# A change to a kernel

A Trainium2 kernel in raw Bass. Each change is traced through the code before it is run; then its result is given, and at the end why.

## The inputs

From the reference program:

~~~python
D_MODEL = 1024
BATCH = 1
SEQ = 256
DEPTH = 2
CONV_WIDTH = D_MODEL // 2
CONV_GROUPS = 8
CONV_KERNEL = 31
N_HEADS = 8
HEAD_DIM = 64
N_KV_HEADS = 2
GQA = N_HEADS // N_KV_HEADS
ATTN_WIDTH = N_HEADS * HEAD_DIM
KV_WIDTH = N_KV_HEADS * HEAD_DIM
MIX_WIDTH = CONV_WIDTH + ATTN_WIDTH
N_BRANCH = 3
IN_WIDTH = 2 * CONV_WIDTH + ATTN_WIDTH + 6 * KV_WIDTH + N_HEADS * N_BRANCH
CMP_BLOCK = 32
CMP_STRIDE = 16
CMP_HIDDEN = 256
SEL_BLOCK = 64
SEL_TOPK = 8
WINDOW = 512
Q_BLOCK = 128
FORCE_BONUS = 1e4
NEG_INF = -1e30
D_FF = 2816
N_EXPERTS = 8
TOP_K = 2
D_FF_EXPERT = 3584
N_DENSE = (DEPTH + 1) // 2
N_MOE = DEPTH // 2
EPS = 1e-6
kernel_name = "hymba_conformer_nsa_moe_block"
_drawn_inputs = setup_inputs
def setup_inputs(seed: int = 0) -> dict:
    key = jax.random.key(seed)
    ks = jax.random.split(key, 32)
    def nrm(k, shape, scale):
        return jax.random.normal(k, shape, jnp.float32) * scale
    L, Dh = DEPTH, HEAD_DIM
    return {
        "x": nrm(ks[0], (BATCH, SEQ, D_MODEL), 1.0),
        "attn_norm_g": 1.0 + nrm(ks[1], (L, D_MODEL), 0.02),
        "w_in": nrm(ks[2], (L, D_MODEL, IN_WIDTH), D_MODEL ** -0.5),
        "conv_dw_w": nrm(ks[3], (L, CONV_KERNEL, CONV_WIDTH), CONV_KERNEL ** -0.5),
        "conv_dw_b": nrm(ks[4], (L, CONV_WIDTH), 0.02),
        "conv_ln_g": 1.0 + nrm(ks[5], (L, CONV_WIDTH), 0.02),
        "conv_ln_b": nrm(ks[6], (L, CONV_WIDTH), 0.02),
        "q_norm_g": 1.0 + nrm(ks[7], (L, Dh), 0.02),
        "k_norm_g": 1.0 + nrm(ks[8], (L, N_BRANCH, Dh), 0.02),
        "cmp_pos_k": nrm(ks[9], (L, CMP_BLOCK, Dh), 0.1),
        "cmp_pos_v": nrm(ks[10], (L, CMP_BLOCK, Dh), 0.1),
        "cmp_k_w1": nrm(ks[11], (L, CMP_BLOCK * Dh, CMP_HIDDEN), (CMP_BLOCK * Dh) ** -0.5),
        "cmp_k_b1": nrm(ks[12], (L, CMP_HIDDEN), 0.02),
        "cmp_k_w2": nrm(ks[13], (L, CMP_HIDDEN, Dh), CMP_HIDDEN ** -0.5),
        "cmp_k_b2": nrm(ks[14], (L, Dh), 0.02),
        "cmp_v_w1": nrm(ks[15], (L, CMP_BLOCK * Dh, CMP_HIDDEN), (CMP_BLOCK * Dh) ** -0.5),
        "cmp_v_b1": nrm(ks[16], (L, CMP_HIDDEN), 0.02),
        "cmp_v_w2": nrm(ks[17], (L, CMP_HIDDEN, Dh), CMP_HIDDEN ** -0.5),
        "cmp_v_b2": nrm(ks[18], (L, Dh), 0.02),
        "w_out": nrm(ks[19], (L, MIX_WIDTH, D_MODEL), MIX_WIDTH ** -0.5),
        "ffn_norm_g": 1.0 + nrm(ks[20], (L, D_MODEL), 0.02),
        "dense_w1": nrm(ks[21], (N_DENSE, D_MODEL, D_FF), D_MODEL ** -0.5),
        "dense_w3": nrm(ks[22], (N_DENSE, D_MODEL, D_FF), D_MODEL ** -0.5),
        "dense_w2": nrm(ks[23], (N_DENSE, D_FF, D_MODEL), D_FF ** -0.5),
        "router_w": nrm(ks[24], (N_MOE, D_MODEL, N_EXPERTS), D_MODEL ** -0.5),
        "moe_w1": nrm(ks[25], (N_MOE, N_EXPERTS, D_MODEL, D_FF_EXPERT), D_MODEL ** -0.5),
        "moe_w3": nrm(ks[26], (N_MOE, N_EXPERTS, D_MODEL, D_FF_EXPERT), D_MODEL ** -0.5),
        "moe_w2": nrm(ks[27], (N_MOE, N_EXPERTS, D_FF_EXPERT, D_MODEL), D_FF_EXPERT ** -0.5),
    }
def setup_inputs(seed=0):
    import zlib
    import numpy as np
    out = dict(_drawn_inputs(seed))
    spreads = {}
    factors = {'q_norm_g': 2.689,
     'k_norm_g': 4.149,
     'cmp_pos_k': 3.113,
     'cmp_k_b1': 8.0,
     'cmp_k_b2': 6.557,
     'cmp_v_b1': 2.822,
     'cmp_v_b2': 3.737}
    for name, (base, spread) in spreads.items():
        noise = np.random.default_rng([zlib.crc32(name.encode()), seed]).standard_normal(out[name].shape)
        drawn = base * np.exp(spread * noise) if base else spread * noise
        out[name] = __import__('jax').numpy.asarray(drawn.astype(out[name].dtype))
    for name, factor in factors.items():
        out[name] = (out[name] * factor).astype(out[name].dtype)
    return out
~~~

## The kernel

This version passes the check below. Parts that the changes do not touch are left out, as marked.

~~~python
from contextlib import ExitStack
import concourse.bass as bass
from concourse import mybir
P = 128
BANK = 512
ALU = mybir.AluOpType
ACT = mybir.ActivationFunctionType
F32 = mybir.dt.float32
F32R = mybir.dt.float32r
I32 = mybir.dt.int32
AX_X = mybir.AxisListType.X
NEG = -1e30
EPS = 1e-6
def hymba_trunk(nc, x, w_in, cmp_k_w1, cmp_v_w1, w_out, dense_w1, dense_w3, dense_w2,
                moe_w1, moe_w3, moe_w2, small, rows, router, out):
    S, D = x.shape
    L = w_in.shape[0]
    CONV = w_out.shape[1] // 2
    HD, KV, G = 64, 2, 4
    H = KV * G
    TAPS = 31
    CMP_BLOCK, CMP_STRIDE = 32, 16
    NCMP = (S - CMP_BLOCK) // CMP_STRIDE + 1
    CPAD = 32
    MC = CPAD + NCMP
# ... lines 26 to 32 left out
    LP = CMP_BLOCK * HD // P
# ... lines 34 to 39 left out
    FCH = FE // BANK
    FB = BANK // P
# ... lines 42 to 45 left out
    col, at = {}, 0
    for name, n in sizes:
        col[name] = at
        at += n
    NSM = at
    assert small.shape[2] == NSM
    SLOTS, SLOT, PIECE, RAW, SPLIT = 4, 8 * BANK, 4 * BANK, 7, 3
    DG = 2 * P
    NDG = FD // DG
# ... lines 55 to 80 left out
    with ctx:
        def sb(name, shape, dt=F32):
            return ctx.enter_context(nc.sbuf_tensor(name, shape, dt))
        def sem(name):
            return ctx.enter_context(nc.semaphore(name))
# ... lines 86 to 95 left out
        par = sb("par", [P, L, NSM])
# ... lines 97 to 99 left out
        before = sb("before", [P, P])
# ... lines 101 to 131 left out
        mixT = attention_phase.enter_context(nc.sbuf_tensor("mixT", [P, KD, S], F32))
# ... lines 133 to 135 left out
        kcT = attention_phase.enter_context(nc.sbuf_tensor("kcT", [P, KV * CPAD], F32))
# ... lines 137 to 143 left out
        z_, qT_, kT_, pt_, u_, y_, sq_, sig_ = carve(
            [NT * ZA, G * S, 2 * S, 2 * 4 * BANK, CC * (PAD + S), CC * S, 2 * BANK, 2 * S])
# ... lines 146 to 163 left out
        probs_early = [spare(0, KV * BANK, 4112) for _ in range(2)]
        spare(2, 2 * LP * 2 * CPAD, 10256)
        blkT = pt_[:, 0:2 * LP * 2 * CPAD].rearrange("p (a l m) -> p a l m", a=2, l=LP)
        probsT_early = spare(2, KV * 2 * BANK, 10256).rearrange("p (b k n) -> p k b n", b=2, k=KV)
        probs_late = [spare(1 + 2 * (n // 2), KV * BANK, (0, 6160, 0, 12304)[1 + 2 * (n // 2)]) for n in range(4)]
        def chunk_part(at):
            return w_split[:, at:at + 2 * KD * P].rearrange("p (a k n) -> p a k n", a=2, k=KD)
        glu_hi = {1: chunk_part(2064), 2: chunk_part(4112)}
        glu_lo = {1: chunk_part(0), 2: chunk_part(6160)}
        z_hi = [w_split[:, at:at + 4 * BANK].rearrange("p (k n) -> p k n", k=4) for at in (2064, 4112)]
        z_lo = [w_split[:, at:at + 4 * BANK].rearrange("p (k n) -> p k n", k=4) for at in (0, 6160)]
        aT_hi, aT_lo = [w_split[:, at:at + KD * S].rearrange("p (k t) -> p k t", k=KD) for at in (8208, 10256)]
        hn_flat = hn[:].rearrange("p i d -> p (i d)")
        zdup = hn_flat[:, 0:NT * 4 * P].rearrange("p (i a e d) -> p i a e d", i=NT, a=4, e=2)
        qn = hn_flat[:, 0:NT * AW].rearrange("p (i g k d) -> p i g k d", i=NT, g=G, k=KV)
        kn = hn_flat[:, NT * AW:NT * AW + NT * 2 * P].rearrange("p (i b k d) -> p i b k d", i=NT, b=2, k=KV)
        probs = [a.rearrange("p (k n) -> p k n", k=KV) for a in probs_early + probs_late]
        free_hn = NT * AW + NT * 2 * P
        negmax, psumr, pscale = [
            hn_flat[:, free_hn + a * 48:free_hn + (a + 1) * 48].rearrange("p (u k g) -> p u k g", k=KV, g=G)
# ... lines 184 to 188 left out
        hT_hi, hT_lo = sb_d("hT_hi", [P, KD, S], F32R), sb_d("hT_lo", [P, KD, S], F32R)
        glu_hi[3], glu_lo[3] = [a[:].rearrange("p k t -> p (k t)").rearrange("p (h k n) -> p h k n", h=2, k=KD)
                                for a in (hT_hi, hT_lo)]
        dact_hi, dact_lo = sb_d("dact_hi", [P, 2, 2, S], F32R), sb_d("dact_lo", [P, 2, 2, S], F32R)
        dsg, dact = sb_d("dsg", [P, 2, 2 * S]), sb_d("dact", [P, 2, 2 * S])
# ... lines 194 to 202 left out
        selT = sb_e("selT", [P, S], F32R)
# ... lines 204 to 207 left out
        bank = [ctx.enter_context(nc.psum_tensor(f"bank{b}", [P, BANK], F32)) for b in range(8)]
        x_loaded, par_loaded = [sem(f"x{i}_loaded") for i in range(NT)], sem("par_loaded")
        glu_arrived = [sem(f"glu{h}_arrived") for h in range(2)]
        slot_arrived = [sem(f"slot{s}_arrived") for s in range(SLOTS)]
        piece_arrived = [sem(f"piece{s}_arrived") for s in range(RAW)]
        const_step, const_ready = sem("const_step"), sem("const_ready")
        pads_ready, mask_ready = sem("pads_ready"), sem("mask_ready")
        ss_ready, ms_ready, rms_ready, hn_ready = sem("ss_ready"), sem("ms_ready"), sem("rms_ready"), sem("hn_ready")
        hT_psum, hT_ready = sem("hT_psum"), sem("hT_ready")
# ... lines 217 to 222 stand in the diff
        blk_clear = sem("blk_clear")
        zdup_ready, zdup_psum, blk_ready = sem("zdup_ready"), sem("zdup_psum"), sem("blk_ready")
        hid_psum, hid_ready, hidT_psum, hidT_ready = sem("hid_psum"), sem("hid_ready"), sem("hidT_psum"), sem("hidT_ready")
        cmp_psum, vc_ready, kcn_ready, kcT_psum, kcT_ready = (
            sem("cmp_psum"), sem("vc_ready"), sem("kcn_ready"), sem("kcT_psum"), sem("kcT_ready"))
        stat_ready, rstat_ready, cstat_ready, rcstat_ready = (
            sem("stat_ready"), sem("rstat_ready"), sem("cstat_ready"), sem("rcstat_ready"))
# ... lines 230 to 264 left out
        def source(kind, l, c):
            if kind == "win":
                n = min(BANK, w_in.shape[2] - c * BANK)
                return w_in[l, :, c * BANK:c * BANK + n].rearrange("(k p) n -> p k n", p=P), KD, n
            if kind == "cmp":
                w = (cmp_k_w1, cmp_v_w1)[c]
                return w[l].rearrange("(k p) n -> p k n", p=P), LP, HID
# ... lines 272 to 277 left out
        def view(kind, l, c):
            _, k, n = source(kind, l, c)
            return slot(slot_of[kind, l, c])[:, 0:k * n].rearrange("p (k n) -> p k n", k=k)
# ... lines 281 to 285 left out
        def last_read(key):
# ... lines 287 to 289 left out
            return {"win": (glu_psum, CC * (l + 1)) if c < 2 else (z_psum, 6 * l + Z_COUNT[c - 2][1]),
# ... lines 291 to 305 left out
        def exp_count(l, n, kv=KV - 1):
            done = sum(KV * un[3] for un in units[:n])
            return l * sum(KV * un[3] for un in units) + done + (kv + 1) * units[n][3]
        def kv_count(l, n, kv=KV - 1):
            return KV * (NU * l + n) + kv + 1
        GLU_BANK = (0, 6, 7, 5)
        Z_COUNT, Z_BANK = ((5, 6), (1, 2), (3, 4)), ((0, 5), (2, 1), (4, 3))
        MEAN_BANK, VAR_BANK, DEV_BANK = (0, 1), (4, 6), (3, 1)
        ZDUP_BANK, HID_BANK, KC_BANK, CS_BANK = (6, 7), 2, 6, 7
# ... lines 315 to 317 left out
        PT_BANK = ((0, 7), (4, 5), (4, 6), (5, 6), (5, 6), (0, 7))
# ... lines 319 to 330 left out
        def _(sp):
# ... lines 332 to 334 left out
            for key in stream:
                if key in slot_of:
                    n = slot_of[key]
                    parts, dst, arrived = (2 * (n % SLOTS), 2 * (n % SLOTS) + 1), slot(n), slot_arrived[n % SLOTS]
                else:
                    t = piece_of[key]
                    parts, dst, arrived = (place(t),), raw(t), piece_arrived[t % RAW]
# ... lines 342 to 344 left out
                src, k, m = source(*key)
                dst = dst[:, 0:k * m].rearrange("p (k n) -> p k n", k=k)
                if key in halved:
                    sp.dma_start(dst[:, :, 0:S], src[:, :, 0:S]).then_inc(glu_arrived[0], 16)
                    if key[2] == 1:
                        for c in range(2):
                            sp.dma_start(view("win", key[1], c)[:, :, S:BANK],
                                         source("win", key[1], c)[0][:, :, S:BANK]).then_inc(glu_arrived[1], 16)
                else:
                    sp.dma_start(dst, src).then_inc(arrived, 16)
            def stream_expert(j, e, first):
# ... lines 356 to 358 left out
                for m, (kind, c, half) in enumerate(expert_stream):
# ... lines 360 to 365 left out
                    if kind == "e2":
                        src = w2[:, c * FB + 2 * half:c * FB + 2 * half + 2, :]
                        dst = raw(t).rearrange("p (k n) -> p k n", k=2)
                    else:
                        src = (w1 if kind == "e1" else w3)[:, 4 * half:4 * half + 4, c * BANK:(c + 1) * BANK]
                        dst = raw(t).rearrange("p (k n) -> p k n", k=4)
                    sp.dma_start(dst, src).then_inc(piece_arrived[t % RAW], 16)
# ... lines 373 to 387 left out
        def _(pl):
# ... lines 389 to 393 left out
            nc.gpsimd.memset(group_mean[:], 1.0 / HD).then_inc(const_step, 1)
# ... lines 395 to 400 left out
            pl.wait_ge(const_step, 10)
# ... lines 402 to 405 left out
            for m, fill in ((cmask, 0.0), (cneg, NEG)):
                nc.gpsimd.affine_select(out=m[:], in_=m[:], compare_op=ALU.is_ge, fill=fill,
                                        base=-(CMP_BLOCK - 1), pattern=[[P, NT], [-CMP_STRIDE, NCMP]],
# ... lines 409 to 411 left out
            for n, p0 in enumerate((0, HD)):
                pl.wait_ge(const_ready, 5 + n)
                blk = group_mean[p0:p0 + HD, HD - p0:2 * HD - p0]
                nc.gpsimd.memset(blk, 0.0).then_inc(const_ready, 1)
            pl.wait_ge(const_ready, 7)
# ... lines 417 to 419 left out
            for l in range(L):
                def norm(m):
                    for i in range(NT):
                        pl.wait_ge(ms_ready, NT * m + i + 1)
                        nc.gpsimd.tensor_tensor(rms[:, i:i + 1], ss[:, i:i + 1], minus_half[:, 0:1],
                                                ALU.pow).then_inc(rms_ready, 1)
                def squares(h):
                    pl.wait_ge(centred_ready, 2 * l + h + 1)
                    part = slice(2 * h, 2 * h + 2)
                    nc.gpsimd.tensor_tensor(u[:, part, PAD:], y[:, part, :], y[:, part, :],
                                            ALU.mult).then_inc(squares_ready, 1)
                def deviations(h):
                    pl.wait_ge(var_ready, 2 * l + h + 1)
                    c = slice(LN0 + 8 * h, LN0 + 8 * h + 8)
                    nc.gpsimd.tensor_tensor(rstat[:, c], stat[:, c], minus_half[:, 0:8], ALU.pow).then_inc(rvar_ready, 1)
                def qk_deviations(i):
                    pl.wait_ge(stat_ready, NT * l + i + 1)
                    nc.gpsimd.tensor_tensor(rstat[:, 12 * i:12 * i + 12], stat[:, 12 * i:12 * i + 12],
                                            minus_half[:, 0:12], ALU.pow).then_inc(rstat_ready, 1)
                def compressed_deviations():
                    pl.wait_ge(cstat_ready, l + 1)
                    nc.gpsimd.tensor_tensor(cstat[0:MC, 1:2], cstat[0:MC, 0:1], minus_half[0:MC, 0:1],
                                            ALU.pow).then_inc(rcstat_ready, 1)
                def weighted(n, kv):
                    i, b, h0, nh = units[n]
                    keys = (i + 1) * P
                    pl.wait_ge(scale_ready, kv_count(l, n, kv))
                    p3 = probs[n][:, kv, :].rearrange("p (h k) -> p h k", h=nh)
                    nc.gpsimd.tensor_tensor(p3, p3, pscale[:, n, kv, 0:nh].unsqueeze(2).to_broadcast([P, nh, keys]),
                                            ALU.mult).then_inc(p_ready, 1)
                if l > 0:
# ... lines 451 to 456 stand in the diff
                weighted(0, 0)
                squares(0)
                weighted(0, 1)
                weighted(1, 0)
                weighted(1, 1)
                deviations(0)
                weighted(2, 0)
                weighted(2, 1)
# ... lines 465 to 474 left out
        def _(sc):
            sc.dma_start(par[:], small.rearrange("l p n -> p l n")).then_inc(par_loaded, 16)
            sc.dma_start(rows_sb[0:33:32, :], rows[:, :]).then_inc(par_loaded, 16)
            sc.dma_start(router_sb[:], router.rearrange("(k p) e -> p k e", p=P)).then_inc(par_loaded, 16)
            def p_(l, name, i=0, n=1):
                return par[:, l, col[name] + i:col[name] + i + n]
            def square_sum(m, i, n):
# ... lines 482 to 485 left out
                part = slice(n * BANK, (n + 1) * BANK)
# ... lines 487 to 500 left out
            for l in range(L):
                square_sums(2 * l)
                if l == 0:
                    sc.wait_ge(par_loaded, 48)
                    for n in range(L):
                        nc.scalar.mul(q_gain[:, n:n + 1], p_(n, "q_g"), HD ** -0.5).then_inc(act_step, 1)
# ... lines 507 to 511 left out
                def z_high(c, part):
# ... lines 513 to 516 left out
                    wait_slot(sc, "win", l, 2 + c)
                    nc.scalar.copy(z_hi[part], view("win", l, 2 + c)[:, 4 * part:4 * part + 4, :]).then_inc(z_hi_ready, 1)
                def gate_of_glu(c):
# ... lines 520 to 522 left out
                    nc.scalar.activation(sig[:, c % 2, :], bank[GLU_BANK[c]][:, S:2 * S],
                                         ACT.Sigmoid).then_inc(sig_ready, 1)
                def doubled(i):
                    sc.wait_ge(z_ready, 6 * l + Z_COUNT[1][i])
                    src = z[:, i, KC0:KC0 + 4 * HD].rearrange("p (a d) -> p a d", a=4)
                    nc.scalar.copy(zdup[:, i], src.unsqueeze(2).to_broadcast([P, 4, 2, HD])).then_inc(zdup_ready, 1)
# ... lines 529 to 557 left out
                def evacuate_cpT(i):
                    sc.wait_ge(cpT_psum, NT * l + i + 1)
                    nc.scalar.copy(cpT[0:2 * CPAD, i, :], bank[CPT_BANK[i]][0:2 * CPAD, :]).then_inc(cpT_ready, 1)
                def evacuate_pT(n, kv):
                    i, b, h0, nh = units[n]
                    sc.wait_ge(pT_psum, kv_count(l, n, kv))
                    src = bank[PT_BANK[n][kv]][:]
                    if i == 0:
                        nc.scalar.copy(probsT_early[:, kv, b, :], src).then_inc(pT_ready, 1)
                    else:
                        nc.scalar.copy(probsT[:, kv, b, :, h0 * P:(h0 + nh) * P],
                                       src.rearrange("p (k n) -> p k n", k=2)).then_inc(pT_ready, 1)
# ... lines 570 to 581 left out
                def glu_high(c):
                    sc.wait_ge(glu_arrived[c // 2], 32 * (l + 1))
                    for half in range(2):
                        nc.scalar.copy(glu_hi[c][:, half], view("win", l, half)[:, :, c * P:(c + 1) * P]) \
                            .then_inc(glu_hi_ready, 1)
# ... lines 587 to 718 left out
            def pair_of_experts(pair, first=False, last=False):
                for q in range(3, 2 * QB):
                    gathered(pair, q)
                for h in range(PAIR):
                    j = pair, h
                    def used(kind, c, half=1):
                        sc.wait_ge(w_used, nth(j, XS, BASE + xplace[kind, c, half] + 1))
# ... lines 726 to 729 left out
                    for c in range(FCH):
# ... lines 731 to 742 left out
                        if c == 3:
                            sc.wait_ge(selT_psum, nth(j, 1, 1))
                            nc.scalar.copy(selT[:], bank[7][:, 0:S]).then_inc(selT_ready, 1)
                            nc.scalar.copy(slot_weight[:], bank[7][:, S:S + 1]).then_inc(selT_ready, 1)
# ... lines 747 to 771 left out
        def _(dv):
# ... lines 773 to 782 left out
            def mean_square(m, i):
                dv.wait_ge(ss_ready, NH * (NT * m + i + 1))
                V.tensor_scalar(ss[:, i:i + 1], half_ms[:, i, 0:1], half_ms[:, i, 1:2], EPS, ALU.add,
                                ALU.add).then_inc(ms_ready, 1)
# ... lines 787 to 807 left out
            def gained(m, i, h=None):
                l, ffn = divmod(m, 2)
                gain = p_(l, "ffn_g" if ffn else "attn_g", 0, KD)
                for h in range(2) if h is None else (h,):
                    q = 2 * i + h
                    dv.wait_ge(hT_psum, 4 * m + q + 1)
                    V.tensor_tensor(hT[:, 4 * h:4 * h + 4, i * P:(i + 1) * P],
                                    bank[TR_BANK[m % 2][q]][:].rearrange("p (k t) -> p k t", k=4),
                                    gain[:, 4 * h:4 * h + 4].unsqueeze(2).to_broadcast([P, 4, P]),
                                    ALU.mult).then_inc(hT_ready, 1)
            def add_to_x(b, i, n):
                part = x_sb[:, i, n * BANK:(n + 1) * BANK]
                return V.tensor_tensor(part, part, bank[b][:], ALU.add)
            def low_part(t, j=None):
                dv.wait_ge(w_hi_ready, nth(j, XS, t + 1))
                V.tensor_tensor(split_part(1, t), raw(t), split_part(0, t).bitcast(F32),
                                ALU.subtract).then_inc(w_lo_ready, 1)
            conv_n = [0]
            def eidx_less():
                V.tensor_scalar(eidx[:], eidx[:], -float(E), None, ALU.add).then_inc(eidx_ready, 1)
            for l in range(L):
                if l == 0:
                    normalise(0)
                def glu(c):
                    dv.wait_ge(sig_ready, CC * l + c + 1)
                    V.tensor_tensor(u[:, c, PAD:], bank[GLU_BANK[c]][:, 0:S], sig[:, c % 2, :], ALU.mult).then_inc(u_ready, 1)
                tap_of, last_step = [0] * CC, [0] * CC
                def next_tap(c):
                    tap = tap_of[c]
                    w = p_(l, "conv_w", c * TAPS + tap)
                    if tap == 0:
                        dv.wait_ge(u_ready, CC * l + c + 1)
                        V.tensor_scalar(y[:, c, :], u[:, c, 0:S], w, p_(l, "conv_b", c), ALU.mult,
                                        ALU.add).then_inc(conv_step, 1)
                    else:
                        dv.wait_ge(conv_step, last_step[c])
                        V.scalar_tensor_tensor(out=y[:, c, :], in0=u[:, c, tap:tap + S], scalar=w,
                                               in1=y[:, c, :], op0=ALU.mult, op1=ALU.add).then_inc(conv_step, 1)
# ... lines 846 to 852 left out
                def attention_low(i, h):
                    part = (slice(None), slice(4 * h, 4 * h + 4), slice(i * P, (i + 1) * P))
                    dv.wait_ge(aT_hi_ready, 4 * l + 2 * i + h + 1)
                    V.tensor_tensor(aT_lo[part], hT[part], aT_hi[part].bitcast(F32), ALU.subtract) \
                        .then_inc(aT_lo_ready, 1)
                def z_low(c, part):
                    dv.wait_ge(z_hi_ready, 4 * l + 2 * (1 - c) + part + 1)
                    V.tensor_tensor(z_lo[part], view("win", l, 2 + c)[:, 4 * part:4 * part + 4, :],
                                    z_hi[part].bitcast(F32), ALU.subtract).then_inc(z_lo_ready, 1)
                def glu_low(c):
                    for half in range(2):
                        dv.wait_ge(glu_hi_ready, 6 * l + 2 * (c - 1) + half + 1)
                        V.tensor_tensor(glu_lo[c][:, half], view("win", l, half)[:, :, c * P:(c + 1) * P],
                                        glu_hi[c][:, half].bitcast(F32), ALU.subtract).then_inc(glu_lo_ready, 1)
# ... lines 867 to 882 stand in the diff
                                         zsq[:, i, :].rearrange("p (h d) -> p h d", d=HD), AX_X, ALU.add))
                    V.tensor_scalar(stat[:, i * 12:(i + 1) * 12], stat[:, i * 12:(i + 1) * 12], 1.0 / HD, EPS,
                                    ALU.mult, ALU.add).then_inc(stat_ready, 1)
                def normalised_z(i):
                    dv.wait_ge(rstat_ready, NT * l + i + 1)
                    rs = rstat[:, i * 12:i * 12 + 8].rearrange("p (k g) -> p k g", k=KV)
                    for kv in range(KV):
                        V.tensor_tensor(qn[:, i, :, kv, :],
                                        z[:, i, kv * G * HD:(kv + 1) * G * HD].rearrange("p (g d) -> p g d", g=G),
                                        rs[:, kv, :].unsqueeze(2).to_broadcast([P, G, HD]),
                                        ALU.mult).then_inc(qkn_ready, 1)
                    for b, k0 in enumerate((KS0, KW0)):
                        V.tensor_tensor(kn[:, i, b], z[:, i, k0:k0 + P].rearrange("p (k d) -> p k d", k=KV),
                                        rstat[:, i * 12 + 8 + 2 * b:i * 12 + 10 + 2 * b].unsqueeze(2)
                                        .to_broadcast([P, KV, HD]), ALU.mult).then_inc(qkn_ready, 1)
                def compressed_keys():
                    dv.wait_ge(cmp_psum, l + 1)
                    V.tensor_copy(vc[0:MC, :], bank[KC_BANK][0:MC, HD:2 * HD]).then_inc(vc_ready, 1)
                    link(V.tensor_copy(kcn[0:MC, 0, :], bank[KC_BANK][0:MC, 0:HD]))
                    link(V.tensor_tensor(kcn[0:MC, 1, :], kcn[0:MC, 0, :], kcn[0:MC, 0, :], ALU.mult))
                    link(V.tensor_reduce(cstat[0:MC, 0:1], kcn[0:MC, 1, :], AX_X, ALU.add))
                    V.tensor_scalar(cstat[0:MC, 0:1], cstat[0:MC, 0:1], 1.0 / HD, EPS, ALU.mult, ALU.add) \
# ... lines 905 to 909 left out
                def finished_ck():
                    dv.wait_ge(kcT_psum, l + 1)
                    for kv in range(KV):
                        r, c = slice(kv * HD, (kv + 1) * HD), slice(kv * CPAD, kv * CPAD + NCMP)
                        o = slice(P + kv * CPAD, P + kv * CPAD + NCMP)
                        V.tensor_scalar(kcT[r, c], bank[KC_BANK][r, o], par[r, l, col["k_g"]:col["k_g"] + 1], None,
# ... lines 916 to 931 left out
                def centred(h):
                    dv.wait_ge(mean_psum, 2 * l + h + 1)
                    part = y[:, 2 * h:2 * h + 2, :]
                    V.tensor_tensor(part, part, bank[MEAN_BANK[h]][:].rearrange("p (c t) -> p c t", c=2),
                                    ALU.subtract).then_inc(centred_ready, 1)
                def variances(h):
                    dv.wait_ge(var_psum, 2 * l + h + 1)
                    V.tensor_scalar(stat[:, LN0 + 8 * h:LN0 + 8 * h + 8], bank[VAR_BANK[h]][:, 0:8], EPS, None,
                                    ALU.add).then_inc(var_ready, 1)
# ... lines 941 to 945 left out
                cpi = cp[:].rearrange("p i g k c -> p i (g k) c")[:, :, :, 0:NCMP]
                cflat = cp[:].rearrange("p i g k c -> p (i g k) c")[:, :, 0:NCMP]
                def compressed_scores():
                    dv.wait_ge(cs_psum, l + 1)
                    cps = bank[CS_BANK][:].rearrange("p (i h c) -> p i h c", i=NT, c=CPAD)[:, :, :, 0:NCMP]
                    link(V.tensor_tensor(cpi, cps, cneg[:].unsqueeze(2).to_broadcast([P, NT, H, NCMP]), ALU.add))
                    link(V.tensor_reduce(cmx[:], cflat, AX_X, ALU.max))
                    V.tensor_tensor(cflat, cflat, cmx[:].unsqueeze(2).to_broadcast([P, NT * H, NCMP]),
                                    ALU.subtract).then_inc(cs_ready, 1)
                def compressed_probs():
                    dv.wait_ge(cexp_ready, l + 1)
                    link(V.tensor_tensor(cpi, cpi, cmask[:].unsqueeze(2).to_broadcast([P, NT, H, NCMP]), ALU.mult))
                    link(V.tensor_reduce(csum[:], cflat, AX_X, ALU.add))
# ... lines 959 to 961 left out
                    for i in range(NT):
                        gv = gates[:, i, :].rearrange("p (k g b) -> p g k b", k=KV, g=G)[:, :, :, 0]
# ... lines 964 to 966 left out
                    V.tensor_tensor(cflat, cflat, crs[:].unsqueeze(2).to_broadcast([P, NT * H, NCMP]),
# ... lines 968 to 972 left out
                def split_low(i, h):
                    part = (slice(None), slice(4 * h, 4 * h + 4), slice(i * P, (i + 1) * P))
                    dv.wait_ge(hTs_hi, 2 * i + h + 1)
                    V.tensor_tensor(hT_lo[part], hT[part], hT_hi[part].bitcast(F32), ALU.subtract) \
                        .then_inc(hTs_ready, 1)
                attention_low(0, 0)
                attention_low(0, 1)
                attention_low(1, 0)
                attention_low(1, 1)
# ... lines 982 to 988 stand in the diff
                conv_taps(0, range(0, 2))
                z_low(1, 0)
                conv_taps(0, range(2, 6))
                z_low(1, 1)
                conv_taps(0, range(6, 7))
                glu(2)
                conv_taps(0, range(7, 9))
# ... lines 996 to 1145 left out
            V.tensor_tensor(r_(5), r_(1), r_(4), ALU.add).then_inc(chosen_ready, 1)
            V.tensor_tensor(rv[:, 2, :], rv[:, 1, :], rv[:, 0, :], ALU.subtract).then_inc(lse_ready, 1)
            def token_low(q):
                i, h = divmod(q, 2)
                dv.wait_ge(h_hi_ready, q + 1)
                V.tensor_tensor(h_lo[:, i, h * BANK:(h + 1) * BANK], bank[HBACK_BANK[q]][:],
                                h_hi[:, i, h * BANK:(h + 1) * BANK].bitcast(F32), ALU.subtract).then_inc(h_split, 1)
# ... lines 1153 to 1187 left out
            def scaled_low(j):
                dv.wait_ge(selT_ready, nth(j, 2, 0))
                for n in range(NH):
                    dv.wait_ge(ye_hi_ready, nth(j, NH, n + 1))
                    V.scalar_tensor_tensor(out=ye_lo[:, n * BANK:(n + 1) * BANK], in0=bank[5 + n][:],
                                           scalar=slot_weight[:, 0:1],
                                           in1=ye_hi[:, n * BANK:(n + 1) * BANK].bitcast(F32),
                                           op0=ALU.mult, op1=ALU.subtract).then_inc(ye_lo_ready, 1)
# ... lines 1196 to 1200 left out
            def pair_of_experts(pair, first=False, last=False):
                for h in range(PAIR):
                    j = pair, h
                    def used(kind, c, half=1):
                        dv.wait_ge(w_used, nth(j, XS, BASE + xplace[kind, c, half] + 1))
                    def actT_low(c):
                        dv.wait_ge(actT_hi_ready, nth(j, FCH, c + 1))
                        V.tensor_tensor(actT_lo[:, c % 2, :], bank[4][:], actT_hi[:, c % 2, :].bitcast(F32),
                                        ALU.subtract).then_inc(actT_ready, 1)
                    done = SPLIT if first and h == 0 else 0
                    for c in range(FCH):
# ... lines 1212 to 1226 left out
                        if c == 0 and not (first and h == 0):
# ... lines 1228 to 1247 left out
        def _(pe):
# ... lines 1249 to 1260 left out
            def product(dst, lhs, rhs, chunks, upper=None):
                for n, k in enumerate(chunks):
                    if upper and n == KD // 2:
                        pe.wait_ge(*upper)
                    last = T.matmul(dst, lhs(k), rhs(k), start=(n == 0), stop=(n == len(chunks) - 1))
                return last
            for l in range(L):
# ... lines 1268 to 1275 left out
                def z_product(c, i):
                    if i == 0:
                        wait_slot(pe, "win", l, 2 + c)
                    w, r = view("win", l, 2 + c), slice(i * P, (i + 1) * P)
                    dst = bank[Z_BANK[c][i]][:, 0:w.shape[2]]
                    if c == 2:
                        product(dst, lambda k: hT[:, k, r], lambda k: w[:, k, :], range(KD)).then_inc(z_psum, 1)
                        return
                    for part in range(2):
                        pe.wait_ge(z_lo_ready, 4 * l + 2 * (1 - c) + part + 1)
                        for k in range(4 * part, 4 * part + 4):
                            hi, lo = z_hi[part][:, k % 4, :], z_lo[part][:, k % 4, :]
                            T.matmul(dst, aT_hi[:, k, r], hi, start=(k == 0), stop=False)
                            T.matmul(dst, aT_hi[:, k, r], lo, start=False, stop=False)
                            last = T.matmul(dst, aT_lo[:, k, r], hi, start=False, stop=(k == KD - 1))
                    last.then_inc(z_psum, 1)
                def glu_product(c):
                    if c % 2 == 0:
                        pe.wait_ge(glu_arrived[c // 2], 32 * (l + 1))
                    if c == 1:
# ... lines 1296 to 1302 stand in the diff
                                T.matmul(dst, hi[:, k, :], aT_lo[:, k, :], start=False, stop=False)
                                last = T.matmul(dst, lo[:, k, :], aT_hi[:, k, :], start=False, stop=(k == KD - 1))
                        last.then_inc(glu_psum, 1)
                        return
                    for half in range(2):
                        w = view("win", l, half)
                        last = product(bank[GLU_BANK[c]][:, half * S:(half + 1) * S],
                                       lambda k: w[:, k, c * P:(c + 1) * P], lambda k: hT[:, k, :], range(KD),
                                       (hT_ready, 4 * (2 * l + 1)) if c == 0 and half == 0 else None)
                    last.then_inc(glu_psum, 1)
                def transpose_zdup(a):
                    for kv in range(KV):
                        for i in range(NT):
                            last = T.transpose(bank[ZDUP_BANK[a]][:, kv * S + i * P:kv * S + (i + 1) * P],
# ... lines 1317 to 1319 left out
                def compress():
                    rows_of = [bank[HID_BANK][a * HD:(a + 1) * HD, 0:HID] for a in range(2)]
                    w = [view("cmp", l, a) for a in range(2)]
                    for k in range(LP):
                        for a in range(2):
                            T.matmul(rows_of[a], blkT[:, a, k, :], w[a][:, k, :], start=(k == 0), stop=False)
                    for a in range(2):
                        last = T.matmul(rows_of[a], ones[r0:r0 + 1, 0:HD], rows_sb[r0:r0 + 1, a * HID:(a + 1) * HID],
# ... lines 1328 to 1335 left out
                def compress_second():
                    pe.wait_ge(hidT_ready, l + 1)
                    for a in range(2):
                        dst = bank[KC_BANK][0:MC, a * HD:(a + 1) * HD]
                        for k in range(2):
                            w2 = par[:, l, col["w2"] + (2 * a + k) * HD:col["w2"] + (2 * a + k + 1) * HD]
                            T.matmul(dst, hidT[:, k, a * HD:a * HD + MC], w2, start=(k == 0), stop=False)
                        last = T.matmul(dst, ones[r0:r0 + 1, 0:MC],
                                        rows_sb[r0:r0 + 1, 2 * HID + a * HD:2 * HID + (a + 1) * HD],
# ... lines 1345 to 1362 left out
                def compressed_score():
                    for i in range(NT):
                        for g in range(G):
                            o = (i * G + g) * KV * CPAD
                            last = T.matmul(bank[CS_BANK][:, o:o + KV * CPAD], qT[:, g, i * P:(i + 1) * P], kcT[:],
                                            start=True, stop=True)
                    last.then_inc(cs_psum, 1)
                def score(n):
                    i, b, h0, nh = units[n]
                    keys = (i + 1) * P
                    for kv in range(KV):
                        T.matmul(bank[S_BANK[n][kv]][:], ident_r[:],
                                 causal_r[:, 2 * P - keys:].unsqueeze(1).to_broadcast([P, nh, keys]),
                                 start=True, stop=False)
                    for h in range(nh):
                        for kv in range(KV):
                            r = slice(kv * HD, (kv + 1) * HD)
# ... lines 1380 to 1393 left out
                def values(i):
                    pe.wait_ge(pT_ready, kv_count(l, last_unit[i]))
                    rows_of = [slice(kv * HD, (kv + 1) * HD) for kv in range(KV)]
                    for kv in range(KV):
                        c = slice(kv * CPAD, kv * CPAD + NCMP)
                        T.matmul(bank[O_BANK[i]][rows_of[kv], :], vc[c, :], cpT[c, i, :], start=True, stop=False)
                    for b in range(2):
                        for k in range(i + 1):
                            for kv in range(KV):
                                v0 = (VS0, VW0)[b] + kv * HD
                                p_t = probsT_early[:, kv, b, :] if i == 0 else probsT[:, kv, b, k, :]
                                last = T.matmul(bank[O_BANK[i]][rows_of[kv], :], z[:, k, v0:v0 + HD], p_t,
                                                start=False, stop=(b == 1 and k == i))
                    last.then_inc(o_psum, 1)
                def transpose_cp(i):
                    for g in range(G):
                        last = T.transpose(bank[CPT_BANK[i]][0:2 * CPAD, g * P:(g + 1) * P],
# ... lines 1411 to 1427 left out
                def spread_deviations(h):
                    pe.wait_ge(rvar_ready, 2 * l + h + 1)
                    for c in range(2):
                        for i in range(NT):
                            for g in range(2):
                                o = LN0 + 8 * h + 2 * (2 * i + c) + g
                                last = T.matmul(bank[DEV_BANK[h]][g * HD:(g + 1) * HD, c * S + i * P:c * S + (i + 1) * P],
                                                rstat[:, o:o + 1].to_broadcast([P, HD]), ident[:],
# ... lines 1436 to 1438 left out
                def project(i, n, chunks):
                    w = view("wout", l, n)
# ... lines 1441 to 1454 left out
                z_product(0, 0)
                pe.wait_ge(zdup_ready, NT * (l + 1))
                pe.wait_ge(u_ready, CC * l + 2)
                transpose_zdup(0)
                pe.wait_ge(u_ready, CC * l + 3)
                transpose_zdup(1)
                pe.wait_ge(u_ready, CC * l + 4)
                z_product(0, 1)
# ... lines 1463 to 1469 stand in the diff
                transpose_k(0)
                pe.wait_ge(z_ready, 6 * l + 3)
                transpose_q(0)
                pe.wait_ge(z_ready, 6 * l + 4)
                transpose_k(1)
                pe.wait_ge(z_ready, 6 * l + 5)
                transpose_q(1)
                transpose_hid()
# ... lines 1478 to 1489 left out
                pe.wait_ge(kcT_ready, KV * (l + 1))
# ... lines 1491 to 1590 left out
                if l == 0:
                    keep_busy(3, 20)
                    pe.wait_ge(hTs_ready, 3)
                    def up(kind, g):
# ... lines 1595 to 1599 left out
                        for f in range(2):
                            dst = bank[(4 if kind == "d1" else 6) + g % 2][:, f * S:(f + 1) * S]
# ... lines 1602 to 1609 left out
                    def down(g):
# ... lines 1611 to 1617 left out
                        for f, n, i in order:
                            first, end = g == 0 and f == 0, g == NDG - 1 and f == 1
                            c = slice(n * BANK, (n + 1) * BANK)
                            dst, r = bank[2 * n + i][:], slice(i * P, (i + 1) * P)
# ... lines 1622 to 1639 left out
            def gather(q):
                (low, part), b = XE_PART[q], XE_BANK[q]
                src = (h_hi, h_lo)[low]
# ... lines 1643 to 1668 left out
            def pair_of_experts(pair, first=False, last_pair=False):
                for h in range(PAIR):
# ... lines 1671 to 1676 left out
                    def up(kind, c):
                        dst = bank[(0 if kind == "e1" else 2) + c % 2][:]
                        if kind == "e1" and c >= 2:
                            pe.wait_ge(act_ready, nth(j, FCH, c - 1))
                        for half in range(2):
                            if h == 0 and kind == "e1" and c == 0:
                                pe.wait_ge(xe_ready, pair * (2 * QB) + (half + 1) * QB)
# ... lines 1684 to 1698 left out
                    def down(c, half):
                        pe.wait_ge(actT_ready, nth(j, FCH, c + 1))
                        hi, lo = split_piece("e2", c, half, 2)
                        for k in range(2):
                            f = slice((2 * half + k) * P, (2 * half + k + 1) * P)
                            first, end = c == 0 and half == 0 and k == 0, c == FCH - 1 and half == 1 and k == 1
                            for n in range(NH):
                                dst, r = bank[5 + n][:], slice(n * BANK, (n + 1) * BANK)
# ... lines 1707 to 1765 left out
def kernel(**inputs):
# ... lines 1767 to 1771 left out
    B, S, D = a["x"].shape
    L, P = a["w_in"].shape[0], 128
    HD, KV, G = 64, 2, 4
# ... lines 1775 to 1790 left out
    rows = np.concatenate([a["cmp_k_b1"], a["cmp_v_b1"], a["cmp_k_b2"], a["cmp_v_b2"]], axis=1)
    wo = a["w_out"]
    half = wo.shape[1] // 2
# ... lines 1794 to 1809 left out
~~~

## The check

Each version is built for the chip and then run in the instruction-level simulator with its race detector on. The run must end, and the outputs must be finite and agree with the reference within bounds. A version can fail by a data race, a semaphore race, a deadlock, NaN or inf, wrong values, a read of memory that it has not written, or a refusal by the build. The simulator fills memory that was never written with NaN and refuses most reads of bytes that still belong to an earlier tile.

## Change 1, to the kernel above

~~~diff
--- before.py
+++ after.py
@@ -217,6 +217,7 @@
         z_hi_ready, z_lo_ready = sem("z_hi_ready"), sem("z_lo_ready")
         aT_hi_ready, aT_lo_ready, glu_hi_ready, glu_lo_ready = (
             sem("aT_hi_ready"), sem("aT_lo_ready"), sem("glu_hi_ready"), sem("glu_lo_ready"))
+        glu3_lo_ready = sem("glu3_lo_ready")
         glu_psum, sig_ready, u_ready, conv_step = sem("glu_psum"), sem("sig_ready"), sem("u_ready"), sem("conv_step")
         conv_done = sem("conv_done")
         z_psum, z_ready = sem("z_psum"), sem("z_ready")
@@ -451,6 +452,10 @@
                     pl.wait_ge(w_used, BASE)
                 nc.gpsimd.memset(blkT[:], 0.0).then_inc(blk_clear, 1)
                 norm(2 * l)
+                for half in range(2):
+                    pl.wait_ge(glu_hi_ready, 6 * l + 5 + half)
+                    nc.gpsimd.tensor_tensor(glu_lo[3][:, half], view("win", l, half)[:, :, 3 * P:4 * P],
+                                            glu_hi[3][:, half].bitcast(F32), ALU.subtract).then_inc(glu3_lo_ready, 1)
                 qk_deviations(0)
                 qk_deviations(1)
                 compressed_deviations()
@@ -867,16 +872,16 @@
                 def blocks(a):
                     dv.wait_ge(blk_clear, l + 1)
                     dv.wait_ge(zdup_psum, 2 * l + a + 1)
-                    for kv in range(KV):
-                        for q in range(2):
-                            r = slice(q * HD, (q + 1) * HD)
-                            src = bank[ZDUP_BANK[a]][r, kv * S:(kv + 1) * S].rearrange("p (c o e) -> p c o e", e=2, o=8)
-                            for half in range(2):
-                                dst = blkT[r, a, 8 * half:8 * half + 8, kv * CPAD:kv * CPAD + NCMP]
-                                V.tensor_tensor(dst, src[:, half:half + NCMP, :, q].rearrange("p c o -> p o c"),
-                                                par[r, l, col["pos"] + a * LP + 8 * half:
-                                                    col["pos"] + a * LP + 8 * half + 8].unsqueeze(2)
-                                                .to_broadcast([HD, 8, NCMP]), ALU.add).then_inc(blk_ready, 1)
+                    for q in range(2):
+                        r = slice(q * HD, (q + 1) * HD)
+                        for kv in range(KV):
+                            dst = blkT[r, a, :, kv * CPAD:kv * CPAD + NCMP]
+                            first = bank[ZDUP_BANK[a]][r, kv * S + q:kv * S + q + 1]
+                            rows = bass.AP(tensor=first.tensor, offset=first.offset,
+                                           ap=[list(first.ap[0]), [2, LP], [CMP_STRIDE, NCMP]])
+                            V.tensor_tensor(dst, rows,
+                                            par[r, l, col["pos"] + a * LP:col["pos"] + (a + 1) * LP].unsqueeze(2)
+                                            .to_broadcast([HD, LP, NCMP]), ALU.add).then_inc(blk_ready, 1)
                 def square_sums_z(i):
                     dv.wait_ge(zsq_ready, 3 * (NT * l + i + 1))
                     link(V.tensor_reduce(stat[:, i * 12:(i + 1) * 12],
@@ -982,7 +987,6 @@
                 glu_low(1)
                 glu_low(2)
                 glu(0)
-                glu_low(3)
                 for _ in range(3):
                     next_tap(0)
                 glu(1)
@@ -1296,7 +1300,10 @@
                         pe.wait_ge(aT_lo_ready, 4 * (l + 1))
                     if c in glu_hi:
                         for half in range(2):
-                            pe.wait_ge(glu_lo_ready, 6 * l + 2 * (c - 1) + half + 1)
+                            if c == 3:
+                                pe.wait_ge(glu3_lo_ready, 2 * l + half + 1)
+                            else:
+                                pe.wait_ge(glu_lo_ready, 4 * l + 2 * (c - 1) + half + 1)
                             dst, hi, lo = bank[GLU_BANK[c]][:, half * S:(half + 1) * S], glu_hi[c][:, half], glu_lo[c][:, half]
                             for k in range(KD):
                                 T.matmul(dst, hi[:, k, :], aT_hi[:, k, :], start=(k == 0), stop=False)
@@ -1463,7 +1470,7 @@
                 pe.wait_ge(par_loaded, 48)
                 wait_slot(pe, "cmp", l, 0)
                 wait_slot(pe, "cmp", l, 1)
-                pe.wait_ge(blk_ready, 16 * l + 16)
+                pe.wait_ge(blk_ready, 8 * l + 8)
                 pe.wait_ge(z_ready, 6 * l + 1)
                 compress()
                 pe.wait_ge(z_ready, 6 * l + 2)
~~~

### Trace

1. The diff, hunk by hunk:
   - Adds semaphore `glu3_lo_ready`.
   - Pool: after `norm(2 * l)`, two subtracts write `glu_lo[3]` (the bytes of `hT_lo`) from the win slots and `glu_hi[3]`.
   - Vector `blocks(a)`: the `half` loop is merged. A hand-built access pattern reads ZDUP banks 6/7, writes `blkT`, and increments `blk_ready` 4 times per call instead of 8.
   - Vector: `glu_low(3)` is removed.
   - PE `glu_product`: c == 3 waits on the new semaphore, and the others use stride 4 on `glu_lo_ready`.
   - PE before `compress()`: `blk_ready` target goes from 16l+16 to 8l+8.

2. Semaphore counts for the low parts. Vector now runs `glu_low(1)` and `glu_low(2)`, two increments each, so 4 per layer. For l=0, PE waits 1,2 at c=1 and 3,4 at c=2; for l=1 it waits 5,6 and 7,8. These match the increments. `glu3_lo_ready` gets 2 per layer: waits are 1,2 then 3,4. Both have one in-order incrementing engine.

3. Does the Pool wait name the right half? `glu_high(c)` increments `glu_hi_ready` twice for each c, and the Vector formula `6 * l + 2 * (c - 1) + half + 1` puts c=3 at 6l+5 and 6l+6. Pool waits `6 * l + 5 + half`: 5,6 and 11,12. Vector's own 6l stride stays for c=1,2, since ScalarE still writes all six halves. That is consistent.

4. Who writes the bytes Pool reads? `glu_hi[3][:, half]` is written by the ScalarE copy carrying that increment. The win columns 384:512 are covered by `sc.wait_ge(glu_arrived[c // 2], 32 * (l + 1))` with c=3, before the same copy. Two 16-counts per layer make 32, the full count for both DMAs, so the data has landed. The Trainium skill's DMA page requires the full increment, and this wait has it. Pool inherits that order through `glu_hi_ready`.

5. When can the win slots be overwritten while Pool still reads? `last_read` gives `(glu_psum, CC * (l + 1))` for c < 2, four products per layer. The c=3 product waits for both Pool increments before its matmuls, and only then can the fourth `glu_psum` arrive. The reload is therefore after Pool's reads.

6. Is `hT_lo` free when Pool writes it in layer 1? The dense phase of layer 0 has PE reading `hT_lo`. Pool first runs `norm(2)`, which waits `ms_ready` counts for norm m=2. Those follow the squares of the updated x, hence Vector's additions of the `down` results. PE issues matmuls in order, so the earlier up products reading `hT_lo` have ended. Before that Pool also has `pl.wait_ge(w_used, BASE)`. In layer 0, `split_low` overwrites `hT_lo` after the FFN norm, which lies downstream of the mixed output and so of the c=3 product. PE reads the bytes at the same place as before, so any attention tensor sharing them already had to stay off them until then. No unordered overwrite comes out of this.

7. Pool legality. Both inputs and the output are SBUF: win slot, `hT_hi` bitcast to F32, `hT_lo` F32R. No PSUM operand is involved, so the GpSimd prohibition is not met. Shapes: `[128, 8, 128]` for each of the three. The output dtype is the F32R that the Vector instruction wrote. Pool neighbours touch `rms` and `stat`, not these bytes, and the second subtract works on the other half, so no Pool-to-Pool read needs a wait.

8. Can Pool's new wait close a cycle? It stands before `qk_deviations(0)`. It needs ScalarE's `glu_high(3)`. The exact ScalarE place is in left-out lines. In the old code Vector waited on that same count before `glu(1)`, with only `attention_low`, `glu_low(1)`, `glu_low(2)` and `glu(0)` ahead. Hence `glu_high(3)` cannot have needed a later Vector result. Of Pool it could need only `blk_clear` and `norm(2 * l)`, both issued first, unless it needed the deviations, which derive from `stat_ready` after z. z statistics come on Vector only behind the old wait, so that dependency would already have hung. No cycle appears.

9. What goes with Vector's removed block? Only the waits for `glu_hi_ready` 6l+5 and 6l+6 go. The following `next_tap(0)` waits `u_ready` and writes `y`; `glu(1)` waits `sig_ready`. `z_low` waits `z_hi_ready` itself. Earlier `glu_low(2)` still waits 6l+4, behind the previous layer's ScalarE work. Neither the y nor the u access used the lost wait as its only order.

10. `blocks` by numbers. NCMP = (256-32)/16+1 = 15, LP = 32*64/128 = 16. Old element for (half, o, c): (half+c)*16 + 2o + q = 16c + 2(8·half+o) + q. New pattern: [2,16],[16,15] from kv*256+q gives 2k+16c+q, with k = 8·half+o. First: k=0,c=0,q=0 → 0. Middle: k=9,c=7,q=1 → 18+112+1 = 131; old half=1,o=1: 8*16+2+1 = 131. Last: 30+224+1 = 255, inside that kv's 256 columns; for kv=1 it is 511, inside the bank. Reads overlap between blocks, which is harmless for a source.

11. Do partitions survive the hand-built form? `first.ap[0]` is retained, so dim 0 has the bank's row step and count 64, with `first.offset` carrying partition q*64. Later steps are 2 and 16 elements, never a row, as the SBUF page of the Trainium skill requires. Output `blkT[r, a, :, ...]` is [64,16,15], and `par[...]` is [64,16] broadcast to 15. All start at partition 0 or 64. One PSUM input only. Local names `rows` and `first` bind inside `blocks` and leave the outer `rows` parameter alone.

12. `blk_ready`: q 2 × kv 2 = 4 per a, 8 per layer. PE waits 8, then 16, so `compress()` sees all writes. `blk_clear` still precedes the writes. Left-out users of either changed semaphore cannot be checked; none printed uses an old stride.

13. The riskiest new access is Pool's write into `hT_lo` with its win-slot read, closed by `pe.wait_ge(glu3_lo_ready, 2 * l + half + 1)` on the consumer side and `pl.wait_ge(glu_hi_ready, 6 * l + 5 + half)` on the producer side. The address arithmetic is identical to the old form. The forecast is a pass, with residual risk in builder handling and unprinted waits.

Verdict before the run: it passes the check (chance of passing: 85 in 100).

### Result

The version passed the check.

## Why change 1 passed

A near version failed with a semaphore race:

~~~text
SemaphoreRace: Pool (I-869) increments semaphore 131:glu_lo_ready from 4 to 5 and is not ordered after PE (I-6427)'s wait for it >= 1, which can be met by DVE (I-3596) (incremented it to 1) and also by this update: on hardware the wait may pass after either.
~~~

From that version to this one:

~~~diff
--- before.py
+++ after.py
@@ -218,4 +218,5 @@
         aT_hi_ready, aT_lo_ready, glu_hi_ready, glu_lo_ready = (
             sem("aT_hi_ready"), sem("aT_lo_ready"), sem("glu_hi_ready"), sem("glu_lo_ready"))
+        glu3_lo_ready = sem("glu3_lo_ready")
         glu_psum, sig_ready, u_ready, conv_step = sem("glu_psum"), sem("sig_ready"), sem("u_ready"), sem("conv_step")
         conv_done = sem("conv_done")
@@ -455,5 +456,5 @@
                     pl.wait_ge(glu_hi_ready, 6 * l + 5 + half)
                     nc.gpsimd.tensor_tensor(glu_lo[3][:, half], view("win", l, half)[:, :, 3 * P:4 * P],
-                                            glu_hi[3][:, half].bitcast(F32), ALU.subtract).then_inc(glu_lo_ready, 1)
+                                            glu_hi[3][:, half].bitcast(F32), ALU.subtract).then_inc(glu3_lo_ready, 1)
                 qk_deviations(0)
                 qk_deviations(1)
@@ -1300,5 +1301,8 @@
                     if c in glu_hi:
                         for half in range(2):
-                            pe.wait_ge(glu_lo_ready, 6 * l + 2 * (c - 1) + half + 1)
+                            if c == 3:
+                                pe.wait_ge(glu3_lo_ready, 2 * l + half + 1)
+                            else:
+                                pe.wait_ge(glu_lo_ready, 4 * l + 2 * (c - 1) + half + 1)
                             dst, hi, lo = bank[GLU_BANK[c]][:, half * S:(half + 1) * S], glu_hi[c][:, half], glu_lo[c][:, half]
                             for k in range(KD):
~~~

The change moves `glu_low(3)` from Vector to Pool, and the easiest thing to break was the meaning of a count. Pool's two subtracts wait only for `glu_hi_ready` at `6 * l + 5 + half`, which is ScalarE's progress. Nothing printed orders them after Vector's `glu_low(1)` or after PE's waits.

The near version let Pool increment `glu_lo_ready`, the semaphore Vector increments for c = 1 and 2. The message names the pair: Pool (I-869) takes it from 4 to 5 and is not ordered after PE (I-6427)'s wait for >= 1, which DVE (I-3596) met in that run. On another schedule Pool's update could meet that wait, and PE could start on `glu_lo[1]` before Vector wrote it (not run).

This version declares `glu3_lo_ready`. Pool alone increments it, and PE waits for `2 * l + half + 1` at c == 3. `glu_lo_ready` keeps Vector as its only printed incrementer, with four increments per layer against waits at `4 * l + 2 * (c - 1) + half + 1`: 1 to 4, then 5 to 8. The kernel before the change was protected because all three `glu_low` calls ran on Vector's one queue.

The deciding rule, behind the message: an increment that a wait does not count, but that could meet it in place of one that it counted, must be ordered after that wait or after the increments that the wait counted. The simulator pass settles nothing about the chip.

The trace in hindsight. Step 2 decided it: it recounts both semaphores and notes "one in-order incrementing engine" for each, though it does not say what sharing one would cause.

Step 5 is false in "waits for both Pool increments before its matmuls": the wait is inside `for half in range(2)`, so half 0's eight k trips follow only 2l+1. Its conclusion stands, since `last.then_inc(glu_psum, 1)` follows both waits.

Step 8 is false in "with only" four helpers ahead: in layer 0 `normalise(0)` also precedes them.

Steps 6, 8 and 9 rested partly on left-out lines, such as the place of `glu_high(3)` and the reuse of `hT_lo`. The checker reported nothing there, nor on the hand-built pattern.

To carry over. When some increments of a counted semaphore move to another engine, check, for every wait that does not count the moved increment, whether that increment is ordered after the wait or after the increments that the wait counted. If it is ordered after neither and could meet the wait in place of a counted increment, matching totals do not suffice; such an order for the new producer's work, or its own semaphore with both sets of counts recomputed, cures it.
